# A change to a kernel

A Trainium2 kernel in Tile. Each change is traced through the code before it is run; then its result is given, and at the end why.

## The inputs

From the reference program:

~~~python
D_MODEL = 1024
BATCH = 1
SEQ = 512
DEPTH = 2
ROPE_THETA = 10000.0
QBLOCK = 128
NORM_EPS = 1e-6
NEG_INF = -1e30
MLA_HEADS = 8
MLA_Q_LORA = 384
MLA_KV_LORA = 256
MLA_NOPE = 64
MLA_ROPE = 32
MLA_V = 64
SWA_HEADS = 8
SWA_KV_HEADS = 2
SWA_HD = 64
SWA_WINDOW = 128
DIFF_HEADS = 4
DIFF_HD = 64
FOX_HEADS = 8
FOX_HD = 64
FORGET_BIAS_MEAN = 3.0
EVEN_WIDTH = MLA_HEADS * MLA_V + SWA_HEADS * SWA_HD
ODD_WIDTH = DIFF_HEADS * 2 * DIFF_HD + FOX_HEADS * FOX_HD
EVEN_SPLITS = [MLA_Q_LORA, MLA_KV_LORA, MLA_ROPE, SWA_HEADS * SWA_HD,
               SWA_KV_HEADS * SWA_HD, SWA_KV_HEADS * SWA_HD, EVEN_WIDTH]
ODD_SPLITS = [DIFF_HEADS * 2 * DIFF_HD, DIFF_HEADS * 2 * DIFF_HD, DIFF_HEADS * 2 * DIFF_HD,
              FOX_HEADS * FOX_HD, FOX_HEADS * FOX_HD, FOX_HEADS * FOX_HD, FOX_HEADS, ODD_WIDTH]
EVEN_IN = sum(EVEN_SPLITS)
ODD_IN = sum(ODD_SPLITS)
N_MIXERS = 2
CONV_WIDTH = 31
HGRN_HEADS = 8
HGRN_DK = D_MODEL // HGRN_HEADS
CHUNK = 64
D_FF = 4 * D_MODEL
def setup_inputs(seed=0):
    out = dict(first_inputs(seed))
    for name, value in second_inputs(seed + 1).items():
        if name != "x":
            out[name + "_2"] = value
    return out
def setup_inputs(seed=0):
    import zlib
    import numpy as np
    out = dict(_drawn_inputs(seed))
    spreads = {}
    factors = {'b_ada': 2.865,
     'g_pre': 4.902,
     'g_post': 6.233,
     'ev_q_norm': 8.0,
     'ev_kv_norm': 8.0,
     'ev_sinks': 8.0,
     'od_subln': 34.402,
     'norm1_g_2': 4.009,
     'ada_b_2': 2.728,
     'conv_dw_b_2': 21.962,
     'conv_ln_g_2': 5.139,
     'conv_ln_b_2': 43.147,
     'hgrn_lb_logits_2': 8.0,
     'hgrn_gn_g_2': 6.204,
     'norm2_g_2': 4.842}
    for name, (base, spread) in spreads.items():
        noise = np.random.default_rng([zlib.crc32(name.encode()), seed]).standard_normal(out[name].shape)
        drawn = base * np.exp(spread * noise) if base else spread * noise
        out[name] = __import__('jax').numpy.asarray(drawn.astype(out[name].dtype))
    for name, factor in factors.items():
        out[name] = (out[name] * factor).astype(out[name].dtype)
    return out
~~~

## The kernel

This version passes the check below. Parts that the changes do not touch are left out, as marked.

~~~python
import math
from contextlib import ExitStack, contextmanager
import numpy as np
import concourse.bass as bass
import concourse.tile as tile
from concourse import mybir
F32 = mybir.dt.float32
F32R = mybir.dt.float32r
I32 = mybir.dt.int32
AF = mybir.ActivationFunctionType
ALU = mybir.AluOpType
PSUM = bass.MemoryType.PSUM
P = 128
D = 1024
T = 512
NTB = T // P
KC = D // P
EPS = 1e-6
BIG = 1e30
TERMS = ((0, 0), (0, 1), (1, 0))
C_ID = 0
C_CM = 128
C_SM = C_CM + 512
C_CH = C_SM + 256
C_SH = C_CH + 256
C_CR = C_SH + 256
C_SR = C_CR + 128
C_OH = C_SR + 128
C_N = C_OH + 8
LEVELS = (1, 2, 4, 8, 16, 32, 64, 128, 256)
def rope_np(seq, dim):
    inv = (np.float32(1) / (np.float32(10000.0) ** (np.arange(0, dim, 2, dtype=np.float32) / np.float32(dim)))).astype(np.float32)
    ang = np.arange(seq, dtype=np.float32)[:, None] * inv[None, :]
    return np.cos(ang).astype(np.float32), np.sin(ang).astype(np.float32)
def constants():
# ... lines 36 to 40 left out
    c[:, C_SM:C_SM + P] = np.where(j > i, 0.0, BIG)
    c[:, C_SM + P:C_SM + 2 * P] = np.where(j <= i, 0.0, BIG)
    for dim, oc, os in ((64, C_CH, C_SH), (32, C_CR, C_SR)):
        co, si = rope_np(T, dim)
        c2 = np.concatenate([co, co], 1).reshape(NTB, P, dim)
        s2 = np.concatenate([-si, si], 1).reshape(NTB, P, dim)
        c[:, oc:oc + NTB * dim] = c2.transpose(1, 0, 2).reshape(P, -1)
        c[:, os:os + NTB * dim] = s2.transpose(1, 0, 2).reshape(P, -1)
    for h in range(8):
        c[:, C_OH + h] = (np.arange(P) % 32 == h).astype(np.float32)
    m = np.zeros((P, 7, P), np.int32)
    for n, h in enumerate(LEVELS[:7]):
        m[:, n, :] = ((i // (2 * h) == j // (2 * h)) & (i // h != j // h)).astype(np.int32)
    return c, m.reshape(P, 7 * P)
def cap(base, off, dims):
    return bass.AP(tensor=base.tensor, offset=base.offset + off, ap=[list(base.ap[0])] + [list(d) for d in dims])
class K:
    def __init__(self, tc, h, es):
        self.tc, self.nc, self.h = tc, tc.nc, h
        nc = self.nc
        pool = lambda name, bufs=1, **kw: es.enter_context(tc.tile_pool(name=name, bufs=bufs, **kw))
        self.cp = pool("cp")
        self.wp = pool("wp")
        self.ap_ = pool("ap")
        self.rp = pool("rp")
        self.sp = pool("sp")
        self.ps = pool("ps", space=PSUM)
        self.dp = pool("dp", space=bass.MemoryType.DRAM)
        self.n = 0
        self.alts, self.turn = {}, {}
        self.cst = self.cp.tile([P, C_N], F32, name="cst")
        nc.scalar.dma_start(out=self.cst, in_=h["cst"])
        self.ident = self.cst[:, C_ID:C_ID + P]
        self.ones = self.cp.tile([P, P], F32, name="ones")
        nc.vector.memset(self.ones, 1.0)
        self.mhalf = self.cp.tile([P, 1], F32, name="mhalf")
        nc.vector.memset(self.mhalf, -0.5)
    def nm(self, s):
        self.n += 1
        return f"{s}_{self.n}"
    def scope(self, **bufs):
        @contextmanager
        def f():
            with self.tc.tile_pool(name=self.nm("wk"), bufs=1, reuse_waits="tile") as p:
                old = (getattr(self, "t4", None), getattr(self, "bufs", None))
                self.t4, self.bufs = p, bufs
                yield p
                self.t4, self.bufs = old
        return f()
    def work(self, tag, shape, dt=F32):
        return self.t4.tile(shape, dt, tag=tag, name=self.nm(tag), bufs=self.bufs[tag])
    def psum(self, tag):
        alts = self.alts.get(tag)
        if alts:
            self.turn[tag] = self.turn.get(tag, -1) + 1
            tag = alts[self.turn[tag] % len(alts)]
        bufs = 2
        return self.ps.tile([P, 512], F32, tag=tag, name=self.nm(tag), bufs=bufs)
    def tmp(self, dt=F32):
        return self.work("t4", [P, 1024], dt)
    def small(self, n=1, bufs=24):
        return self.sp.tile([P, 8], F32, tag="sm", name=self.nm("sm"), bufs=bufs)[:, :n]
    def act_tiles(self):
        hi = self.ap_.tile([P, KC, T], F32R, tag="hTh", name=self.nm("hTh"), bufs=1)
        lo = self.ap_.tile([P, KC, T], F32R, tag="hTl", name=self.nm("hTl"), bufs=1)
        return hi, lo
    def split(self, hi, lo, src, scale=None):
        nc = self.nc
        if scale is None:
            nc.scalar.copy(out=hi, in_=src)
            nc.vector.tensor_tensor(out=lo, in0=src, in1=hi.bitcast(F32), op=ALU.subtract)
        else:
            nc.scalar.activation(out=hi, in_=src, func=AF.Copy if isinstance(scale, float) else AF.Identity, scale=scale)
            nc.vector.scalar_tensor_tensor(out=lo, in0=src, scalar=scale, in1=hi.bitcast(F32), op0=ALU.mult, op1=ALU.subtract)
    def mm3(self, out, lt, rt, start, stop):
        for n, (a, b) in enumerate(TERMS):
            self.nc.tensor.matmul(out, lhsT=lt[a], rhs=rt[b], start=start and n == 0, stop=stop and n == 2)
    def wgran(self, w, k0, nk, c0, cw):
        n = nk * cw
        raw = self.wp.tile([P, 1024], F32, tag="raw", name=self.nm("raw"), bufs=4)
        self.nc.sync.dma_start(
            out=raw[:, :n].rearrange("p (k c) -> p k c", c=cw),
            in_=w[k0 * P:(k0 + nk) * P, c0:c0 + cw].rearrange("(k p) c -> p k c", p=P))
        hl = self.wp.tile([P, 2, 1024], F32R, tag="hl", name=self.nm("hl"), bufs=5)
        self.split(hl[:, 0, :n], hl[:, 1, :n], raw[:, :n])
        return hl[:, :, :n].rearrange("p a (k c) -> p a k c", c=cw)
    def wload(self, w, c0, cw, kc, gk=None):
        gk = gk or max(1, 1024 // cw)
        gs = []
        for k0 in range(0, kc, gk):
            nk = min(gk, kc - k0)
            g = self.wgran(w, k0, nk, c0, cw)
            gs += [(g, k) for k in range(nk)]
        return gs
    def gemm_x(self, act, w, c0, cw, kc, evac, tag="mm", subs=None):
        gs = self.wload(w, c0, cw, kc)
        subs = subs or [(0, cw)]
        for tb in range(NTB):
# ... lines 139 to 146 left out
            evac(tb, outs if len(subs) > 1 else outs[0])
    def gemm_w(self, act, w, c0, cw, kc, evac, tag="mm"):
        gs = self.wload(w, c0, cw, kc)
        for m in range((cw + P - 1) // P):
            ps = self.psum(tag)
            mw = min(P, cw - m * P)
            for k in range(kc):
                g, j = gs[k]
                self.mm3(ps[:mw], [g[:, a, j, m * P:m * P + mw] for a in range(2)],
                         [a[:, k, :] for a in act], k == 0, k == kc - 1)
            evac(m, ps)
    def rstd(self, ss, n, cols=1):
        nc = self.nc
        r = self.small(cols)
        nc.gpsimd.tensor_scalar(out=r, in0=ss, scalar1=1.0 / n, scalar2=EPS, op0=ALU.mult, op1=ALU.add)
        r2 = self.small(cols)
        nc.gpsimd.tensor_tensor(out=r2, in0=r, in1=self.mhalf.to_broadcast([P, cols]) if cols > 1 else self.mhalf, op=ALU.pow)
        return r2
    def cond(self, c):
        nc = self.nc
        row = self.sp.tile([8, P], F32, tag="crow", name=self.nm("crow"), bufs=1)
        nc.scalar.dma_start(out=row, in_=c.rearrange("o (k p) -> (o k) p", p=P))
        ps = self.psum("tp")
        nc.tensor.transpose(ps[:, :8], row, self.ident[:8, :8])
        col = self.cp.tile([P, 8], F32, name=self.nm("ccol"))
        nc.scalar.activation(out=col, in_=ps[:, :8], func=AF.Silu)
        return col
    def ada(self, ccol, w, b, c0, kind, g=None):
        nc = self.nc
        row = self.dp.tile([D], F32, name=self.nm("row"))
        for half in range(2):
            o0 = c0 + half * 512
            ps = self.psum("mm")
            arow = self.rp.tile([1, 512], F32, tag="arow", name=self.nm("arow"), bufs=2)
            nc.sync.dma_start(out=arow, in_=b[o0:o0 + 512].unsqueeze(0))
            for gk in range(4):
                raw = self.wp.tile([P, 1024], F32, tag="raw", name=self.nm("raw"), bufs=4)
                nc.sync.dma_start(out=raw.rearrange("p (k c) -> p k c", c=512),
                                  in_=w[gk * 256:(gk + 1) * 256, o0:o0 + 512].rearrange("(k p) c -> p k c", p=P))
                for k in range(2):
                    kk = gk * 2 + k
                    for j in range(4):
                        nc.tensor.matmul(ps[32 * j:32 * j + 1, :P], lhsT=ccol[:, kk:kk + 1],
                                         rhs=raw[:, k * 512 + j * P:k * 512 + (j + 1) * P],
                                         start=kk == 0, stop=kk == 7, tile_position=(0, 32 * j))
            for j in range(4):
                nc.vector.tensor_tensor(out=arow[:, j * P:(j + 1) * P], in0=ps[32 * j:32 * j + 1, :P],
                                        in1=arow[:, j * P:(j + 1) * P], op=ALU.add)
            if g is not None:
                gr = self.tmp()[:1, :512]
                nc.sync.dma_start(out=gr, in_=g[half * 512:(half + 1) * 512].unsqueeze(0))
                nc.vector.scalar_tensor_tensor(out=arow, in0=arow, scalar=1.0 if kind == "scale" else 0.0, in1=gr,
                                               op0=ALU.add, op1=ALU.mult)
            nc.sync.dma_start(out=row[half * 512:(half + 1) * 512].unsqueeze(0), in_=arow)
        return row
    def spread(self, row):
        t = self.work("rows", [P, D])
        self.nc.sync.dma_start(out=t, in_=row.partition_broadcast(P))
        return t
    def sumsq(self, src, junk):
        ss = self.small()
        self.nc.scalar.activation(out=junk, in_=src, func=AF.Square, accum_out=ss)
        return ss
    def to_T(self, act, tb, h):
        nc = self.nc
        for half in range(2):
            ps = self.psum("tp")
            for j in range(4):
                nc.tensor.transpose(ps[:, j * P:(j + 1) * P], h[:, (4 * half + j) * P:(4 * half + j + 1) * P], self.ident)
            v = ps.rearrange("p (j t) -> p j t", t=P)
            sl = lambda a: a[:, 4 * half:4 * half + 4, tb * P:(tb + 1) * P]
            self.split(sl(act[0]), sl(act[1]), v)
    def prenorm(self, act, tb, x, S, B):
        nc = self.nc
        h = self.tmp()
        r = self.rstd(self.sumsq(x, h), D)
        nc.vector.scalar_tensor_tensor(out=h, in0=x, scalar=r, in1=S, op0=ALU.mult, op1=ALU.mult)
        nc.gpsimd.tensor_tensor(out=h, in0=h, in1=B, op=ALU.add)
        self.to_T(act, tb, h)
    def rope(self, out, src, tb, nh, dim, co, so):
        nc = self.nc
        half = dim // 2
        cs = self.cst[:, co + tb * dim:co + (tb + 1) * dim]
        sn = self.cst[:, so + tb * dim:so + (tb + 1) * dim]
        hs = src.ap[1][0] if len(src.ap) == 3 else dim
        swap = cap(src, half, [(hs, nh), (-half, 2), (1, half)])
        u = self.tmp()[:, :nh * dim]
        nc.vector.tensor_tensor(out=u.rearrange("p (n t h) -> p n t h", t=2, h=half), in0=swap,
                                in1=cap(sn, 0, [(0, nh), (half, 2), (1, half)]), op=ALU.mult)
        nc.vector.tensor_tensor(out=out, in0=src, in1=cap(cs, 0, [(0, nh), (1, dim)]), op=ALU.mult)
        nc.gpsimd.tensor_tensor(out=out, in0=out, in1=u.rearrange("p (n d) -> p n d", d=dim), op=ALU.add)
    def softmax(self, ps, n, mask, init=BIG, sink=None, norm=True):
        nc = self.nc
        s = p = self.work("s", [P, 512])[:, :n]
        mn, sm, r = self.small(), self.small(), self.small()
        nc.vector.tensor_tensor_reduce(out=s, in0=ps[:, :n], in1=mask, scale=1.0, scalar=init,
# ... lines 243 to 255 left out
    def p_T(self, p, nb):
        ps = self.psum("tp")
        for b in range(nb):
            self.nc.tensor.transpose(ps[:, b * P:(b + 1) * P], p[:, b * P:(b + 1) * P], self.ident)
        t = self.work("pt", [P, 1024], F32R)
        hi, lo = t[:, :nb * P], t[:, 512:512 + nb * P]
        self.split(hi, lo, ps[:, :nb * P])
        return hi, lo
    def heads_T(self, src, n, sel, scale=None, tag="b4"):
        ps = self.psum("tp")
        for tb in range(NTB):
            self.nc.tensor.transpose(ps[:n, tb * P:(tb + 1) * P], sel(src, tb), self.ident)
        t = self.b4()
        self.split(t[:n, 0], t[:n, 1], ps[:n], scale)
        return t
    def b4(self):
        return self.work("b4", [P, 2, T], F32R)
    def pv(self, out, V, vc, vw, pts, q0, b0, nb):
        for b in range(nb):
            self.mm3(out[:vw, q0:q0 + P], [V[b0 + b][:, a, vc:vc + vw] for a in range(2)],
                     [p[:, b * P:(b + 1) * P] for p in pts], b == 0, b == nb - 1)
    def scores(self, rows, q, k, qb, k0, n, extra=None):
        ps = self.psum("sc")
        self.mm3(ps[:, :n], [q[rows, a, qb * P:(qb + 1) * P] for a in range(2)],
                 [k[rows, a, k0:k0 + n] for a in range(2)], True, extra is None)
        if extra is not None:
            A, Bh = extra
            self.nc.tensor.matmul(ps[:, :n], lhsT=A[:, qb * P:(qb + 1) * P], rhs=Bh[:, k0:k0 + n], start=False, stop=True)
        return ps
    def gate_chunk(self, ps, oc):
        nc = self.nc
        t = self.tmp()
        th, sg = t[:, :512], t[:, 512:]
        nc.scalar.activation(out=th, in_=ps, func=AF.Tanh, scale=0.5)
        nc.vector.scalar_tensor_tensor(out=sg, in0=th, scalar=1.0, in1=ps, op0=ALU.add, op1=ALU.mult)
        nc.vector.scalar_tensor_tensor(out=oc, in0=oc, scalar=0.5, in1=sg, op0=ALU.mult, op1=ALU.mult)
    def vec_cols(self):
        nc, h = self.nc, self.h
        rows = self.sp.tile([64, P], F32, tag="vrow", name="vrow", bufs=1)
        self.vc = self.cp.tile([P, 64], F32, name="vcols")
# ... lines 296 to 303 left out
        ps = self.psum("tp")
        nc.tensor.transpose(ps[:, :r], rows[:r], self.ident[:r, :r])
        nc.vector.tensor_copy(out=self.vc[:, :r], in_=ps[:, :r])
    def vcol(self, key, i):
        o = self.vo[key] + i
        return self.vc[:, o:o + 1]
    def out_first(self, o, w, xsrc, xdst, GG, S, B, act_out):
        nc = self.nc
        oT = self.act_tiles()
        for c in range(KC):
            self.split(oT[0][:, c], oT[1][:, c], o[:, c])
        ys, sss = {}, {}
        def ev0(tb, ps):
            y = self.tmp()
            ys[tb] = y
            sss[tb] = self.sumsq(ps, y[:, 512:])
            nc.scalar.copy(out=y[:, :512], in_=ps)
        self.gemm_x(oT, w, 0, 512, KC, ev0)
        nxt = {}
        def ev1(tb, ps):
            y = ys[tb]
            x = self.tmp()
            nc.scalar.dma_start(out=x, in_=xsrc[tb * P:(tb + 1) * P, :])
            s1 = self.sumsq(ps, y[:, 512:])
            ss = self.small()
            nc.vector.tensor_tensor(out=ss, in0=s1, in1=sss[tb], op=ALU.add)
            r = self.rstd(ss, D)
            nc.vector.scalar_tensor_tensor(out=y[:, 512:], in0=ps, scalar=r, in1=GG[:, 512:], op0=ALU.mult, op1=ALU.mult)
            nc.vector.scalar_tensor_tensor(out=y[:, :512], in0=y[:, :512], scalar=r, in1=GG[:, :512], op0=ALU.mult, op1=ALU.mult)
            nc.vector.tensor_tensor(out=x, in0=x, in1=y, op=ALU.add)
            nc.scalar.dma_start(out=xdst[tb * P:(tb + 1) * P, :], in_=x)
            nxt[tb] = x
            if tb == 0:
                nxt["act"] = act_out()
            self.prenorm(nxt["act"], tb, x, S, B)
        self.gemm_x(oT, w, 512, 512, KC, ev1)
        return nxt["act"]
    def even(self, act):
        nc, h = self.nc, self.h
        w = h["ev_w_in"][0]
        qk = self.dp.tile([T, 8, 192], F32, name="qk_e")
        sqd = self.dp.tile([T, 10, 64], F32, name="sq_e")
        lat = {}
        def ev_cq(tb, ps):
            t = self.tmp()
            lat[tb] = t
            ss = self.sumsq(ps[:, :384], t[:, :384])
            r = self.rstd(ss, 384)
            nc.scalar.activation(out=t[:, :384], in_=ps[:, :384], func=AF.Identity, scale=r)
        self.gemm_x(act, w, 0, 384, KC, ev_cq)
        def ev_ckv(tb, ps):
            t = lat[tb]
            ss = self.sumsq(ps[:, :256], t[:, 384:640])
            r = self.rstd(ss, 256)
            nc.scalar.activation(out=t[:, 384:640], in_=ps[:, :256], func=AF.Identity, scale=r)
            kr = t[:, 640:672]
            self.rope(kr.rearrange("p (n d) -> p n d", n=1), ps[:, 256:288].rearrange("p (n d) -> p n d", n=1), tb, 1, 32, C_CR, C_SR)
            nc.scalar.dma_start(out=qk[tb * P:(tb + 1) * P, :, 160:192], in_=cap(kr, 0, [(0, 8), (1, 32)]))
# ... lines 362 to 370 left out
            def __init__(self, ts, a):
                self.ts, self.a = ts, a
            def __getitem__(self, ix):
                _, k, t = ix
                return self.ts[k][:, self.a, t]
        V = [self.work("V", [P, 2, 512], F32R) for _ in range(NTB)]
        def ev_q(tb, pss):
            t = self.tmp()
            for g in range(2):
                v = pss[g][:, :384].rearrange("p (n d) -> p n d", d=96)
                tv = t[:, g * 384:(g + 1) * 384].rearrange("p (n d) -> p n d", d=96)
                nc.scalar.copy(out=tv[:, :, 0:64], in_=v[:, :, 0:64])
                self.rope(tv[:, :, 64:96], v[:, :, 64:96], tb, 4, 32, C_CR, C_SR)
            nc.scalar.dma_start(out=qk[tb * P:(tb + 1) * P, :, 0:96], in_=t[:, :768].rearrange("p (n d) -> p n d", d=96))
        self.gemm_x([L(cT[:3], 0), L(cT[:3], 1)], h["ev_w_uq"][0], 0, 768, 3, ev_q, subs=[(0, 384), (384, 384)])
        def ev_kv(tb, pss):
            t = self.tmp()
            for g in range(2):
                v = pss[g].rearrange("p (n d) -> p n d", d=128)
                nc.scalar.copy(out=t[:, g * 256:(g + 1) * 256].rearrange("p (n d) -> p n d", d=64), in_=v[:, :, 0:64])
                sl = lambda a: V[tb][:, a, g * 256:(g + 1) * 256].rearrange("p (n d) -> p n d", d=64)
                self.split(sl(0), sl(1), v[:, :, 64:128])
            nc.scalar.dma_start(out=qk[tb * P:(tb + 1) * P, :, 96:160], in_=t[:, :512].rearrange("p (n d) -> p n d", d=64))
        self.gemm_x([L(cT[3:], 0), L(cT[3:], 1)], h["ev_w_ukv"][0], 0, 1024, 2, ev_kv, subs=[(0, 512), (512, 512)])
        def ev_sq(tb, ps):
            t = self.tmp()[:, :512]
            self.rope(t.rearrange("p (n d) -> p n d", d=64), ps.rearrange("p (n d) -> p n d", d=64), tb, 8, 64, C_CH, C_SH)
            nc.scalar.dma_start(out=sqd[tb * P:(tb + 1) * P, 0:8, :], in_=t.rearrange("p (n d) -> p n d", d=64))
        SV = self.work("SV", [P, 2, NTB, P], F32R)
        def ev_sk(tb, ps):
            t = self.tmp()[:, :128]
            self.rope(t.rearrange("p (n d) -> p n d", d=64), ps[:, :128].rearrange("p (n d) -> p n d", d=64), tb, 2, 64, C_CH, C_SH)
            nc.scalar.dma_start(out=sqd[tb * P:(tb + 1) * P, 8:10, :], in_=t.rearrange("p (n d) -> p n d", d=64))
            self.split(SV[:, 0, tb], SV[:, 1, tb], ps[:, 128:256])
# ... lines 405 to 419 left out
        def gate(c, cw=256):
            def e(m, ps):
                self.gate_chunk(ps, o[:, c + m, :])
            self.gemm_w(act, w, 1440 + c * P, cw, KC, e)
# ... lines 424 to 465 left out
    def odd(self, act):
        nc, h = self.nc, self.h
        w = h["od_w_in"][0]
        dqk = self.dp.tile([T, 2, 512], F32, name="dqk")
        lam_init = 0.8 - 0.6 * math.exp(-0.3 * 1)
        def ev_rope(i):
            def e(tb, ps):
                t = self.tmp()[:, :512]
                self.rope(t.rearrange("p (n d) -> p n d", d=64), ps.rearrange("p (n d) -> p n d", d=64), tb, 8, 64, C_CH, C_SH)
                nc.scalar.dma_start(out=dqk[tb * P:(tb + 1) * P, i, :], in_=t)
            return e
        def ev_v(V):
            def e(tb, ps):
                V.append(self.work("V", [P, 2, 512], F32R))
                self.split(V[tb][:, 0], V[tb][:, 1], ps)
            return e
        lp = self.work("lp", [1, 4, 64], F32)
# ... lines 483 to 491 left out
        nlam = self.cp.tile([P, 1], F32, name="nlam")
        nc.gpsimd.partition_broadcast(nlam, nl[:1])
        sub = self.cp.tile([P, 1], F32, name="sub")
# ... lines 495 to 497 left out
        V = []
        self.gemm_x(act, w, 1024, 512, KC, ev_v(V))
        o = self.otile()
        A = self.work("foxA", [P, T], F32R)
# ... lines 502 to 550 left out
        def gate(c):
            def e(m, ps):
                self.gate_chunk(ps, o[:, c + m, :])
            self.gemm_w(act, w, 3080 + c * P, 256, KC, e)
# ... lines 555 to 567 left out
        def fqk(p2):
            res = [None] * 4
            def e(base, scale):
                def f(m, ps):
                    t = self.b4()
                    self.split(t[:, 0], t[:, 1], ps, scale)
                    res[base + m] = t
                return f
            self.gemm_w(act, w, 1536 + p2 * 256, 256, KC, e(0, -0.125))
            self.gemm_w(act, w, 2048 + p2 * 256, 256, KC, e(2, None))
            return res
# ... lines 579 to 594 left out
        return o
    def headnorm(self, out, pv, gcol):
        nc = self.nc
        t = self.tmp()
        nc.scalar.activation(out=t[:, :512], in_=pv, func=AF.Square)
        ps = self.psum("mm")
        nc.tensor.matmul(ps, lhsT=self.ones, rhs=t[:, :512], start=True, stop=True)
        l = t[:, 512:]
        nc.scalar.activation(out=l, in_=ps, func=AF.Ln, scale=1.0 / P, bias=self.epsc)
        nc.scalar.activation(out=l, in_=l, func=AF.Exp, scale=-0.5)
        nc.vector.scalar_tensor_tensor(out=out, in0=pv, scalar=gcol, in1=l, op0=ALU.mult, op1=ALU.mult)
    def acc_x(self, xr, G):
        nc = self.nc
        def make(n):
            def e(tb, ps):
                t = self.tmp()[:, :512]
                nc.vector.tensor_tensor(out=t, in0=ps, in1=G[:, n * 512:(n + 1) * 512], op=ALU.mult)
                xs = xr[tb][:, n * 512:(n + 1) * 512]
                nc.gpsimd.tensor_tensor(out=xs, in0=xs, in1=t, op=ALU.add)
            return e
        return make
    def mlp(self, act, w1, w2, xr, G, last):
        nc = self.nc
        mk = self.acc_x(xr, G)
        for q in range(4):
            hid = []
            def ev(m, ps):
                t = self.tmp()
                r, a = t[:, :512], t[:, 512:]
                nc.scalar.activation(out=r, in_=ps, func=AF.Relu)
                nc.gpsimd.tensor_tensor(out=a, in0=r, in1=r, op=ALU.mult)
                hl = self.work("hid", [P, 2, T], F32R)
                self.split(hl[:, 0], hl[:, 1], a)
                hid.append(hl)
# ... lines 629 to 631 left out
                def __init__(self, a):
                    self.a = a
                def __getitem__(self, ix):
                    _, k, t = ix
                    return hid[k][:, self.a, t]
# ... lines 637 to 641 left out
    def conv(self, act):
# ... lines 643 to 654 left out
            def ev_a(m, ps):
                pa[m] = self.tmp()
                nc.scalar.copy(out=pa[m][:, :512], in_=ps)
            self.gemm_w(act, w, c * P, 256, KC, ev_a)
            def ev_g(m, ps):
                t = pa[m]
                nc.scalar.activation(out=t[:, 512:], in_=ps, func=AF.Sigmoid)
                u = self.work("u", [P, T + 30], F32)
                nc.gpsimd.memset(u[:, :15], 0.0)
                nc.gpsimd.memset(u[:, T + 15:], 0.0)
                nc.gpsimd.tensor_tensor(out=u[:, 15:T + 15], in0=t[:, :512], in1=t[:, 512:], op=ALU.mult)
                cc = c + m
                yc = y[cc]
                nc.vector.tensor_scalar(out=yc, in0=u[:, 0:T], scalar1=dw[:, cc, 0:1], scalar2=self.vcol("conv_dw_b_2", cc),
                                        op0=ALU.mult, op1=ALU.add)
                for j in range(1, 31):
                    nc.vector.scalar_tensor_tensor(out=yc, in0=u[:, j:j + T], scalar=dw[:, cc, j:j + 1], in1=yc,
                                                   op0=ALU.mult, op1=ALU.add)
# ... lines 673 to 675 left out
        for tb in range(NTB):
            st = self.small(12 // 2 * 1, bufs=24) if False else self.sp.tile([P, 2, 6], F32, tag="bst", name=self.nm("bst"), bufs=2)
# ... lines 678 to 703 left out
    def otile(self):
        return self.xp.tile([P, KC, T], F32, tag="o", name=self.nm("o"), bufs=1)
    def olist(self):
        ts = [self.xp.tile([P, 2, T], F32, tag="xr", name=self.nm("ol"), bufs=4) for _ in range(4)]
        return [ts[c // 2][:, c % 2] for c in range(KC)]
    def hgrn(self, act):
        nc, h = self.nc, self.h
        w = h["hgrn_w_in_2"][0]
        masks = self.work("masks", [P, 7, P], I32)
        nc.scalar.dma_start(out=masks, in_=h["cmask"].rearrange("p (n k) -> p n k", k=P))
        l0 = self.vo["hgrn_lb_logits_2"]
        lo0, lo1 = self.vc[:, l0:l0 + 8], self.vc[:, l0 + 8:l0 + 16]
        lbt = self.cp.tile([P, 4, 8], F32, name="lbt")
# ... lines 717 to 727 left out
        om = self.cp.tile([P, 8], F32, name="om")
        nc.vector.tensor_scalar(out=om, in0=lb, scalar1=-1.0, scalar2=1.0, op0=ALU.mult, op1=ALU.add)
        o = self.olist()
        V = []
        def vload(g):
            V.clear()
            def e(tb, ps):
                V.append(self.work("V", [P, 2, 256], F32R))
                self.split(V[tb][:, 0], V[tb][:, 1], ps[:, :256])
            self.gemm_x(act, w, 3072 + g * 256, 256, KC, e)
        def head(hd):
            lbc, omc = lb[:, hd:hd + 1], om[:, hd:hd + 1]
            X = self.work("X", [P, 4, T], F32)
            F = self.tmp().rearrange("p (i t) -> p i t", i=2)
            tq = self.tmp()
            q, kk = tq[:, :512], tq[:, 512:]
            def ev_q(m, ps):
                nc.scalar.activation(out=kk, in_=ps, func=AF.Sigmoid)
                nc.vector.tensor_tensor(out=q, in0=ps, in1=kk, op=ALU.mult)
            def ev_z(i):
                def e(m, ps):
                    nc.scalar.activation(out=F[:, i], in_=ps, func=AF.Sigmoid)
                    nc.scalar.activation(out=X[:, 3 - i], in_=ps, func=AF.Sigmoid, scale=-1.0)
                    nc.vector.tensor_scalar(out=F[:, i], in0=F[:, i], scalar1=omc, scalar2=lbc, op0=ALU.mult, op1=ALU.add)
                return e
            self.gemm_w(act, w, hd * P, P, KC, ev_q)
            self.gemm_w(act, w, 1024 + hd * P, P, KC, ev_z(0))
            self.gemm_w(act, w, 2048 + hd * P, P, KC, ev_z(1))
            nc.vector.tensor_scalar(out=X[:, 2:4], in0=X[:, 2:4], scalar1=omc, scalar2=None, op0=ALU.mult)
            nc.vector.tensor_tensor(out=X[:, 0], in0=q, in1=F[:, 1], op=ALU.mult)
            nc.vector.tensor_tensor(out=X[:, 1], in0=q, in1=F[:, 0], op=ALU.mult)
            nc.gpsimd.tensor_tensor(out=kk, in0=X[:, 2], in1=X[:, 3], op=ALU.add)
            AT = self.work("AT", [P, 2, NTB, T], F32R)
            Ad = self.work("Ad", [P, T], F32)
            def operands(qs, ks):
                r = []
                for s in (qs, ks):
                    t = self.tmp(F32R)
                    hi, lo = t[:, :512], t[:, 512:]
                    if len(s.ap) == 4:
                        v = lambda a: a.rearrange("p (b two h) -> p b two h", two=2, h=s.ap[3][1])
                        nc.scalar.copy(out=v(hi), in_=s)
                        nc.vector.tensor_tensor(out=v(lo), in0=s, in1=v(hi.bitcast(F32)), op=ALU.subtract)
                    else:
                        self.split(hi, lo, s)
                    r.append((hi, lo))
                return r
            def prod(out, ops, s0, t0, tn):
                (qh, ql), (kh, kl) = ops
                s_, t_ = slice(s0, s0 + P), slice(t0, t0 + tn)
                self.mm3(out, [kh[:, s_], kl[:, s_]], [qh[:, t_], ql[:, t_]], True, True)
            def blocks(ops, f=lambda b: b):
                ps = self.psum("sc")
                for b in range(NTB):
                    prod(ps[:, b * P:(b + 1) * P], ops, b * P, f(b) * P, P)
                return ps
            nc.scalar.copy(out=Ad, in_=blocks(operands(q, kk)))
            Tt, tw = F, T
            for n, hh in enumerate(LEVELS):
                nb = T // (2 * hh)
                qs = cap(X[:, 0], 0, [(2 * hh, nb), (T + hh, 2), (1, hh)])
                ks = cap(X[:, 3], 0, [(2 * hh, nb), (hh - T, 2), (1, hh)])
                ops = operands(qs, ks)
                if hh < P:
                    ps = blocks(ops)
                    nc.vector.copy_predicated(out=Ad.rearrange("p (b k) -> p b k", k=P),
                                              mask=cap(masks[:, n], 0, [(0, NTB), (1, P)]),
                                              data=ps.rearrange("p (b k) -> p b k", k=P))
                elif hh == P:
                    ps = blocks(ops, lambda b: b ^ 1)
                    self.split(*[cap(AT[:, a], P, [(2 * (T + P), 2), (T - P, 2), (1, P)]) for a in range(2)],
                               ps.rearrange("p (i j k) -> p i j k", i=2, k=P))
                else:
                    for i in range(2):
                        ps = self.psum("sc")
                        for j in range(2):
                            prod(ps[:, j * 256:(j + 1) * 256], ops, (2 * i + j) * P, 256 * (1 - i), 256)
                        self.split(*[cap(AT[:, a], 2 * T * i + 256 * (1 - i), [(T, 2), (1, 256)]) for a in range(2)],
                                   ps.rearrange("p (j k) -> p j k", k=256))
                if hh < 256:
                    lt = cap(Tt, 0, [(Tt.ap[1][0], 2), (2, nb), (0, hh)])
                    xr = cap(X[:, 1], hh, [(T, 2), (2 * hh, nb), (1, hh)])
                    nc.vector.tensor_tensor(out=xr, in0=xr, in1=lt, op=ALU.mult)
                    rt = cap(Tt, Tt.ap[1][0] + 1, [(-Tt.ap[1][0], 2), (2, nb), (0, hh)])
                    xl = cap(X[:, 0], 0, [(3 * T, 2), (2 * hh, nb), (1, hh)])
                    nc.gpsimd.tensor_tensor(out=xl, in0=xl, in1=rt, op=ALU.mult)
                    Tn = self.work("Tt", [P, 2, 256], F32)
                    nw = tw // 2
                    nc.gpsimd.tensor_tensor(out=Tn[:, :, :nw], in0=cap(Tt, 0, [(Tt.ap[1][0], 2), (2, nw)]),
                                            in1=cap(Tt, 1, [(Tt.ap[1][0], 2), (2, nw)]), op=ALU.mult)
                    Tt, tw = Tn, nw
            self.split(*[cap(AT[:, a], 0, [(T + P, NTB), (1, P)]) for a in range(2)], Ad.rearrange("p (b k) -> p b k", k=P))
            pv = self.psum("pv")
            vc = (hd % 2) * P
            for sb in range(NTB):
                self.mm3(pv, [V[sb][:, a, vc:vc + P] for a in range(2)], [AT[:, a, sb] for a in range(2)], sb == 0, sb == NTB - 1)
            self.headnorm(o[hd], pv, self.vcol("hgrn_gn_g_2", hd))
            def ev_g(m, ps):
                t = self.tmp()
                sg, gs = t[:, :512], t[:, 512:]
                nc.scalar.activation(out=sg, in_=ps, func=AF.Sigmoid)
                nc.vector.tensor_tensor(out=gs, in0=ps, in1=sg, op=ALU.mult)
                nc.gpsimd.tensor_tensor(out=o[hd], in0=o[hd], in1=gs, op=ALU.mult)
# ... lines 831 to 836 left out
def build(tc, h, upto=99):
    nc = tc.nc
    with ExitStack() as es:
        k = K(tc, h, es)
        k.epsc = k.cp.tile([P, 1], F32, name="epsc")
        nc.vector.memset(k.epsc, EPS)
        x_in = h["x"][0]
        out = h["out"][0]
        x1 = k.dp.tile([T, D], F32, name="x1")
        x2 = k.dp.tile([T, D], F32, name="x2")
        x4 = k.dp.tile([T, D], F32, name="x4")
        wa, ba = h["w_ada"], h["b_ada"]
        wa2, ba2 = h["ada_w_2"], h["ada_b_2"]
        with k.scope(t4=10, rows=2):
# ... lines 851 to 861 left out
            k.nsink = k.cp.tile([P, 8], F32, name="nsink")
# ... lines 863 to 865 left out
            S, B = k.spread(rS), k.spread(rB)
# ... lines 867 to 869 left out
        def first(i, mixer, act, xsrc, xdst, wout, **bufs):
            with tc.tile_pool(name="xp", bufs=1, reuse_waits="tile") as k.xp:
                with k.scope(**bufs):
                    o = mixer(act)
                    rows = [k.ada(cc, wa[i], ba[i], 2048, "gatepost", h["g_post"][i])]
                    if i == 0:
                        rows += [k.ada(cc, wa[1], ba[1], 1024, "scale", h["g_pre"][1]),
                                 k.ada(cc, wa[1], ba[1], 0, "shift")]
                    else:
                        rows += [k.ada(cc2, wa2[0], ba2[0], 1024, "scale", h["norm1_g_2"][0]),
                                 k.ada(cc2, wa2[0], ba2[0], 0, "shift")]
                with k.scope(t4=12, rows=3):
                    GG, S, B = [k.spread(r) for r in rows]
                    return k.out_first(o, wout, xsrc, xdst, GG, S, B, k.act_tiles)
        act = first(0, k.even, act, x_in, out if upto == 1 else x1, h["ev_w_out"][0], t4=5, s=6, pt=4, b4=5, V=4, SV=1)
        if upto == 1:
            return
        act = first(1, k.odd, act, x1, out if upto == 2 else x2, h["od_w_out"][0], t4=4, s=6, pt=4, b4=5, V=4, foxA=1, foxB=1, foxBh=2, lp=1)
        if upto == 2:
            return
        def second(i, act, mixer, xsrc, **bufs):
            with k.scope(**bufs):
                o = mixer(act)
                rows = [k.ada(cc2, wa2[i], ba2[i], 2048, "gate"),
                        k.ada(cc2, wa2[i], ba2[i], 4096, "scale", h["norm2_g_2"][i]),
                        k.ada(cc2, wa2[i], ba2[i], 3072, "shift")]
            with k.scope(t4=12, rows=3):
                G, S, B = [k.spread(r) for r in rows]
                if i == 0:
                    oT = o
                else:
                    oT = k.act_tiles()
                    for c in range(KC):
                        k.split(oT[0][:, c], oT[1][:, c], o[c])
                xr = []
                for tb in range(NTB):
                    t = k.xp.tile([P, D], F32, tag="xr", name=k.nm("xr"), bufs=4)
                    nc.scalar.dma_start(out=t, in_=xsrc[tb * P:(tb + 1) * P, :])
                    xr.append(t)
                mk = k.acc_x(xr, G)
                w = h["conv_w_out_2" if i == 0 else "hgrn_w_out_2"][0]
                st = {}
                def fin(tb, ps):
                    mk(1)(tb, ps)
                    if tb == 0:
                        st["act"] = k.act_tiles()
                    k.prenorm(st["act"], tb, xr[tb], S, B)
                k.gemm_x(oT, w, 0, 512, KC, mk(0))
                k.gemm_x(oT, w, 512, 512, KC, fin)
            return st["act"], xr
        with tc.tile_pool(name="xp", bufs=1, reuse_waits="tile") as k.xp:
# ... lines 921 to 925 left out
            with k.scope(t4=7, hid=11, rows=3):
# ... lines 927 to 929 left out
                G, S, B = [k.spread(r) for r in rows]
                st = {}
                def last(tb):
                    nc.scalar.dma_start(out=(out if upto == 4 else x4)[tb * P:(tb + 1) * P, :], in_=xr[tb])
                    if tb == 0:
                        st["act"] = k.act_tiles()
                    k.prenorm(st["act"], tb, xr[tb], S, B)
                k.mlp(act, h["mlp_w1_2"][0], h["mlp_w2_2"][0], xr, G, last)
                act = st["act"]
            if upto == 4:
                return
        with tc.tile_pool(name="xp", bufs=1, reuse_waits="tile") as k.xp:
            act, xr = second(1, act, k.hgrn, x4, t4=9, masks=1, V=4, X=2, AT=1, Ad=2, Tt=2)
            if upto == 5:
                for tb in range(NTB):
                    nc.sync.dma_start(out=out[tb * P:(tb + 1) * P, :], in_=xr[tb])
                return
            with k.scope(t4=7, hid=11, rows=3):
                G = k.spread(k.ada(cc2, wa2[1], ba2[1], 5120, "gate"))
                fg = k.spread(h["final_g_2"])
                def last(tb):
                    t = k.tmp()
                    r = k.rstd(k.sumsq(xr[tb], t), D)
                    nc.vector.scalar_tensor_tensor(out=t, in0=xr[tb], scalar=r, in1=fg, op0=ALU.mult, op1=ALU.mult)
                    nc.scalar.dma_start(out=out[tb * P:(tb + 1) * P, :], in_=t)
                k.mlp(act, h["mlp_w1_2"][1], h["mlp_w2_2"][1], xr, G, last)
_INS = ["x", "c", "w_ada", "b_ada", "g_pre", "g_post", "ev_w_in", "ev_q_norm", "ev_kv_norm", "ev_w_uq", "ev_w_ukv",
# ... lines 957 to 960 left out
def kernel(**inputs):
# ... lines 962 to 966 left out
    for name in _INS + ["cst", "cmask"]:
# ... lines 968 to 970 left out
        args[name] = nc.dram_tensor(key, a.shape, mybir.dt.from_np(a.dtype), kind="ExternalInput").ap()
    args["out"] = nc.dram_tensor("out_0_dram", (1, T, D), F32, kind="ExternalOutput").ap()
# ... lines 973 to 977 left out
~~~

## The check

Each version is built for the chip and then run in the instruction-level simulator with its race detector on. The run must end, and the outputs must be finite and agree with the reference within bounds. A version can fail by a data race, a semaphore race, a deadlock, NaN or inf, wrong values, a read of memory that it has not written, or a refusal by the build. The simulator fills memory that was never written with NaN and refuses most reads of bytes that still belong to an earlier tile. Tile gives a tile its slot at its first write; tiles of one tag take their slots in the order in which the code first writes them, while other ready work may be reordered; a deadlock over slots is found when the kernel is built. The race detector takes semaphore waits and drains, with what follows from them, as order. Queue order serves between TensorE's matmuls and transposes, except in the row-tile case below; on another engine it does not order a compute instruction's write after an earlier compute instruction's read, whatever the distance. It also counts as data races, when nothing orders them, two engines on one PSUM bank and 32-partition quadrant, reads included; two matmuls from different row tiles of one tiling mode into one bank and quadrant; and two Pool instructions in which different Q7 cores both read or both write the same 16 partitions, the cores being counted from each operand's start partition. A wait on an engine's compute instruction covers its earlier compute instructions. Most reads of SBUF or PSUM bytes last written under another tensor's name are refused, padding included.

## Change 1, to the kernel above

~~~diff
--- before.py
+++ after.py
@@ -6,7 +6,7 @@
 from concourse import mybir
 F32 = mybir.dt.float32
 F32R = mybir.dt.float32r
-I32 = mybir.dt.int32
+U8 = mybir.dt.uint8
 AF = mybir.ActivationFunctionType
 ALU = mybir.AluOpType
 PSUM = bass.MemoryType.PSUM
@@ -48,9 +48,9 @@
         c[:, os:os + NTB * dim] = s2.transpose(1, 0, 2).reshape(P, -1)
     for h in range(8):
         c[:, C_OH + h] = (np.arange(P) % 32 == h).astype(np.float32)
-    m = np.zeros((P, 7, P), np.int32)
+    m = np.zeros((P, 7, P), np.uint8)
     for n, h in enumerate(LEVELS[:7]):
-        m[:, n, :] = ((i // (2 * h) == j // (2 * h)) & (i // h != j // h)).astype(np.int32)
+        m[:, n, :] = ((i // (2 * h) == j // (2 * h)) & (i // h != j // h)).astype(np.uint8)
     return c, m.reshape(P, 7 * P)
 def cap(base, off, dims):
     return bass.AP(tensor=base.tensor, offset=base.offset + off, ap=[list(base.ap[0])] + [list(d) for d in dims])
@@ -67,7 +67,7 @@
         self.ps = pool("ps", space=PSUM)
         self.dp = pool("dp", space=bass.MemoryType.DRAM)
         self.n = 0
-        self.alts, self.turn = {}, {}
+        self.alts, self.turn = {"hn": ["tq"], "lv": ["sc", "tp"]}, {}
         self.cst = self.cp.tile([P, C_N], F32, name="cst")
         nc.scalar.dma_start(out=self.cst, in_=h["cst"])
         self.ident = self.cst[:, C_ID:C_ID + P]
@@ -94,7 +94,7 @@
         if alts:
             self.turn[tag] = self.turn.get(tag, -1) + 1
             tag = alts[self.turn[tag] % len(alts)]
-        bufs = 2
+        bufs = {"mm": 2, "sc": 2, "tp": 2, "pv": 1, "tq": 1}[tag]
         return self.ps.tile([P, 512], F32, tag=tag, name=self.nm(tag), bufs=bufs)
     def tmp(self, dt=F32):
         return self.work("t4", [P, 1024], dt)
@@ -262,7 +262,7 @@
         self.split(hi, lo, ps[:, :nb * P])
         return hi, lo
     def heads_T(self, src, n, sel, scale=None, tag="b4"):
-        ps = self.psum("tp")
+        ps = self.psum("tq")
         for tb in range(NTB):
             self.nc.tensor.transpose(ps[:n, tb * P:(tb + 1) * P], sel(src, tb), self.ident)
         t = self.b4()
@@ -284,7 +284,7 @@
         return ps
     def gate_chunk(self, ps, oc):
         nc = self.nc
-        t = self.tmp()
+        t = self.work("gt", [P, 1024])
         th, sg = t[:, :512], t[:, 512:]
         nc.scalar.activation(out=th, in_=ps, func=AF.Tanh, scale=0.5)
         nc.vector.scalar_tensor_tensor(out=sg, in0=th, scalar=1.0, in1=ps, op0=ALU.add, op1=ALU.mult)
@@ -595,9 +595,9 @@
         return o
     def headnorm(self, out, pv, gcol):
         nc = self.nc
-        t = self.tmp()
+        t = self.work("hn", [P, 1024])
         nc.scalar.activation(out=t[:, :512], in_=pv, func=AF.Square)
-        ps = self.psum("mm")
+        ps = self.psum("hn")
         nc.tensor.matmul(ps, lhsT=self.ones, rhs=t[:, :512], start=True, stop=True)
         l = t[:, 512:]
         nc.scalar.activation(out=l, in_=ps, func=AF.Ln, scale=1.0 / P, bias=self.epsc)
@@ -709,7 +709,7 @@
     def hgrn(self, act):
         nc, h = self.nc, self.h
         w = h["hgrn_w_in_2"][0]
-        masks = self.work("masks", [P, 7, P], I32)
+        masks = self.work("masks", [P, 7, P], U8)
         nc.scalar.dma_start(out=masks, in_=h["cmask"].rearrange("p (n k) -> p n k", k=P))
         l0 = self.vo["hgrn_lb_logits_2"]
         lo0, lo1 = self.vc[:, l0:l0 + 8], self.vc[:, l0 + 8:l0 + 16]
@@ -738,9 +738,8 @@
         def head(hd):
             lbc, omc = lb[:, hd:hd + 1], om[:, hd:hd + 1]
             X = self.work("X", [P, 4, T], F32)
-            F = self.tmp().rearrange("p (i t) -> p i t", i=2)
-            tq = self.tmp()
-            q, kk = tq[:, :512], tq[:, 512:]
+            F = self.work("F", [P, 2, T])
+            q, kk = X[:, 0], X[:, 1]
             def ev_q(m, ps):
                 nc.scalar.activation(out=kk, in_=ps, func=AF.Sigmoid)
                 nc.vector.tensor_tensor(out=q, in0=ps, in1=kk, op=ALU.mult)
@@ -754,15 +753,13 @@
             self.gemm_w(act, w, 1024 + hd * P, P, KC, ev_z(0))
             self.gemm_w(act, w, 2048 + hd * P, P, KC, ev_z(1))
             nc.vector.tensor_scalar(out=X[:, 2:4], in0=X[:, 2:4], scalar1=omc, scalar2=None, op0=ALU.mult)
-            nc.vector.tensor_tensor(out=X[:, 0], in0=q, in1=F[:, 1], op=ALU.mult)
-            nc.vector.tensor_tensor(out=X[:, 1], in0=q, in1=F[:, 0], op=ALU.mult)
             nc.gpsimd.tensor_tensor(out=kk, in0=X[:, 2], in1=X[:, 3], op=ALU.add)
             AT = self.work("AT", [P, 2, NTB, T], F32R)
             Ad = self.work("Ad", [P, T], F32)
             def operands(qs, ks):
                 r = []
                 for s in (qs, ks):
-                    t = self.tmp(F32R)
+                    t = self.work("op", [P, 1024], F32R)
                     hi, lo = t[:, :512], t[:, 512:]
                     if len(s.ap) == 4:
                         v = lambda a: a.rearrange("p (b two h) -> p b two h", two=2, h=s.ap[3][1])
@@ -777,11 +774,13 @@
                 s_, t_ = slice(s0, s0 + P), slice(t0, t0 + tn)
                 self.mm3(out, [kh[:, s_], kl[:, s_]], [qh[:, t_], ql[:, t_]], True, True)
             def blocks(ops, f=lambda b: b):
-                ps = self.psum("sc")
+                ps = self.psum("lv")
                 for b in range(NTB):
                     prod(ps[:, b * P:(b + 1) * P], ops, b * P, f(b) * P, P)
                 return ps
             nc.scalar.copy(out=Ad, in_=blocks(operands(q, kk)))
+            nc.vector.tensor_tensor(out=X[:, 1], in0=q, in1=F[:, 0], op=ALU.mult)
+            nc.vector.tensor_tensor(out=X[:, 0], in0=q, in1=F[:, 1], op=ALU.mult)
             Tt, tw = F, T
             for n, hh in enumerate(LEVELS):
                 nb = T // (2 * hh)
@@ -799,7 +798,7 @@
                                ps.rearrange("p (i j k) -> p i j k", i=2, k=P))
                 else:
                     for i in range(2):
-                        ps = self.psum("sc")
+                        ps = self.psum("lv")
                         for j in range(2):
                             prod(ps[:, j * 256:(j + 1) * 256], ops, (2 * i + j) * P, 256 * (1 - i), 256)
                         self.split(*[cap(AT[:, a], 2 * T * i + 256 * (1 - i), [(T, 2), (1, 256)]) for a in range(2)],
@@ -823,7 +822,7 @@
                 self.mm3(pv, [V[sb][:, a, vc:vc + P] for a in range(2)], [AT[:, a, sb] for a in range(2)], sb == 0, sb == NTB - 1)
             self.headnorm(o[hd], pv, self.vcol("hgrn_gn_g_2", hd))
             def ev_g(m, ps):
-                t = self.tmp()
+                t = self.work("gt", [P, 1024])
                 sg, gs = t[:, :512], t[:, 512:]
                 nc.scalar.activation(out=sg, in_=ps, func=AF.Sigmoid)
                 nc.vector.tensor_tensor(out=gs, in0=ps, in1=sg, op=ALU.mult)
@@ -881,10 +880,10 @@
                 with k.scope(t4=12, rows=3):
                     GG, S, B = [k.spread(r) for r in rows]
                     return k.out_first(o, wout, xsrc, xdst, GG, S, B, k.act_tiles)
-        act = first(0, k.even, act, x_in, out if upto == 1 else x1, h["ev_w_out"][0], t4=5, s=6, pt=4, b4=5, V=4, SV=1)
+        act = first(0, k.even, act, x_in, out if upto == 1 else x1, h["ev_w_out"][0], t4=4, gt=1, s=6, pt=4, b4=5, V=4, SV=1)
         if upto == 1:
             return
-        act = first(1, k.odd, act, x1, out if upto == 2 else x2, h["od_w_out"][0], t4=4, s=6, pt=4, b4=5, V=4, foxA=1, foxB=1, foxBh=2, lp=1)
+        act = first(1, k.odd, act, x1, out if upto == 2 else x2, h["od_w_out"][0], t4=3, gt=1, hn=1, s=6, pt=4, b4=4, V=4, foxA=1, foxB=1, foxBh=2, lp=1)
         if upto == 2:
             return
         def second(i, act, mixer, xsrc, **bufs):
@@ -939,7 +938,7 @@
             if upto == 4:
                 return
         with tc.tile_pool(name="xp", bufs=1, reuse_waits="tile") as k.xp:
-            act, xr = second(1, act, k.hgrn, x4, t4=9, masks=1, V=4, X=2, AT=1, Ad=2, Tt=2)
+            act, xr = second(1, act, k.hgrn, x4, masks=1, V=6, X=2, F=2, op=6, hn=1, gt=1, AT=1, Ad=1, Tt=2, t4=1)
             if upto == 5:
                 for tb in range(NTB):
                     nc.sync.dma_start(out=out[tb * P:(tb + 1) * P, :], in_=xr[tb])
~~~

### Trace

1. The diff, hunk by hunk.
- `I32` becomes `U8`, and the host mask array becomes uint8, still `[P, 7*P]`.
- `alts` gains `"hn": ["tq"]` and `"lv": ["sc", "tp"]`. PSUM bufs become a dictionary: mm 2, sc 2, tp 2, pv 1, tq 1.
- `heads_T` takes PSUM tag `tq`.
- `gate_chunk` and hgrn's `ev_g` take work tag `gt`.
- `headnorm` takes work tag `hn` and PSUM tag `hn`, which resolves to `tq`.
- The `masks` tile becomes U8.
- `F` gets its own tag. `q, kk` become `X[:, 0], X[:, 1]`. The two products with F move after the first `blocks`, in reversed order. `operands` uses tag `op`, and the level products use `lv`.
- Buffer counts change for even, odd and hgrn.

2. PSUM. Each tile is `[P, 512]` F32, which is 2048 bytes or one bank. 2+2+2+1+1 = 8 banks, the limit. Before, the visible tags mm, sc, tp and pv had 2 each, also 8. The lookup `[tag]` runs after the alternation. The first `lv` gives turn 0, so `sc`, then `tp`, then `sc`. `hn` always gives `tq`. Every printed tag is a key, so no printed call misses.

3. Does the single `tq` or `pv` block itself in hgrn? A head takes `pv`, and its four `mm3` calls fill it. `headnorm` then squares it into `hn`, takes `tq`, and reads `tq` with Ln. The last `scalar_tensor_tensor` reads `pv` and `l`. No holder of `tq` needs another `tq`, and the next head's `pv` follows that read. This closes for hgrn. For diff, fox, mla and `swa_pair` the lines are left out, so how many `pv` tiles they hold at once is not decided here.

4. `q` and `kk` in `X`. `ev_q` writes `kk = X[:, 1]` with the sigmoid of ps, then `q = X[:, 0] = ps * kk`. `ev_z` writes `X[:, 3]`, then `X[:, 2]`. The Pool add then overwrites `X[:, 1]` with the sum of rows 2 and 3. The sigmoid there has already been consumed by the multiply, and that write-after-read is one Tile tracks. `operands(q, kk)` reads both: each has two AP dims, so `len(s.ap) == 4` is false and the split branch runs. All rows are written before they are read.

5. The moved products. Does the in-place form destroy `q` early? First `X[:, 1] = q * F[:, 0]`, while `X[:, 0]` still holds q. Then `X[:, 0] = q * F[:, 1]`, with output and input at the same elements. In the opposite order the second product would have been wrong, but this order gives the old values. `kk` is last read by `operands`, before its overwrite.

6. Levels. At hh=1, nb=256: `qs` takes `X[:, 0]` at offset 0 and `X[:, 1]` at 1, as before. `Tt = F` is a tile rather than a rearranged view, yet `cap(Tt, ...)` and `Tt.ap[1][0]` were already applied to the `Tn` tile. The stride is 512 either way. At hh=16, `tw` has halved to 32. At hh=128, `Tn` holds 2 entries per direction. At hh=256 there is no update. Values are unchanged.

7. Slots. `operands` takes two `op` tiles, and 6 slots cover three calls. `X`, `F` and `Tt` keep 2. `Ad=1`: the next head's `Ad` waits for the split into `AT`, which waits on nothing later. `V=6`: each group takes 4, and the next group's third tile waits for the previous group's heads, which are earlier work. `t4=1` serves `gr` in `ada`, one live at a time. Nothing cycles in the printed lines.

8. U8 mask. `copy_predicated` on VectorE reads the mask from SBUF at one byte per element. `data` is the single PSUM tensor input, and a 1-byte operand may start anywhere. The DRAM tensor takes its dtype from numpy and the tile is U8, so the DMA does not cast. The Trainium skill does not give the mask dtypes of this instruction; nothing found objects to uint8.

9. Odd scope: t4 drops by 4096 bytes, b4 by 4096, and gt and hn add 4096 each: net 0. Even: t4 drops by 4096 and gt adds 4096: net 0.

10. Hgrn scope, per partition, before: t4 9×4096=36864, masks 3584, V 4×2048=8192, X 16384, AT 16384, Ad 4096, Tt 4096, sum 89600. After: masks 896, V 12288, X 16384, F 8192, op 24576, hn 4096, gt 4096, AT 16384, Ad 2048, Tt 4096, t4 4096, sum 97152. Growth is 7552 bytes. Is there room?

11. Pools open at that time.
- wp: raw 4×4096 and hl 5×8192 = 57344.
- ap: two `[P, 8, 512]` tiles = 32768.
- rp: 2×2048 = 4096.
- xp: xr 4×4096 = 16384.
- sp: 24×32 + 512 + 512 + 2×64 = 1920.
- cp: cst 1672×4 = 6688, ones 512, vcols 256, lbt 128, and eight small columns (mhalf, two ccol, epsc, nsink, nlam, sub, om) at 32 = 256, sum 7840.

The fixed part is 120352. This is a lower bound, since left-out lines may add tiles.

12. Before: 120352 + 89600 = 209952. After: 120352 + 97152 = 217504. "SBUF — State Buffer" in the Trainium skill puts the usable space at about 208 KiB, 212992 bytes: 224 KiB less the 16 KiB descriptor scratch. The old version fits with 3040 to spare; the new one is over by 4512.

13. Is the limit consistent with the passing code? Even: t4 20480, s 12288, pt 16384, b4 20480, V 16384, SV 4096, sum 90112. With xp's `o` of 16384 in place of `xr`, and the same rest, the total is near 210464, just under 212992. Can an item of the new sum vanish? `raw`, `hl`, `hTh` and `hTl` belong to pools opened in `K.__init__` and held to the end. `xp` stays open around `second`. All hgrn tags are written: `t4` through `ada` with `norm2_g_2`, the rest in `head`. None can be dropped. The overflow stands, even without sp and small columns: 217504 − 1920 − 256 = 215328, still above.

14. Weighing. The arithmetic of the reordered head holds and PSUM is exactly full. The SBUF total of the hgrn scope exceeds the usable size on every schedule, and it is met at allocation, before any run. Single `pv` and `tq` slots in the left-out attention lines are only a possible deadlock. The forecast is a build refusal for lack of SBUF space. What remains uncertain is the exact limit, which is stated only approximately.

Verdict before the run: the build refuses it (chance of passing: 20 in 100).

### Result

The version was refused by the build.

~~~text
ValueError: Not enough space for pool "wk_2309" with 94.875 kb per partition, max_allocated=0 in MemoryType.SB. There was 90.3125 kb per partition left
  Pool allocated at kernel.py:84
  line 973, in kernel: build(tc, args)
  line 838, in build: with ExitStack() as es:
~~~

## Trying a fix

Steps 10 and 12 found it: 97152 bytes are the message's 94.875 kb, against 90.3125 kb (92480 bytes) left, so 4672 must go. `op=4` frees 8192 and still double-buffers the pairs. Separately, `t4=4` leaves `rope`'s `u` no slot beside four `lat` tiles; `gt` can hold it.

~~~diff
--- before.py
+++ after.py
@@ -231,5 +231,5 @@
         hs = src.ap[1][0] if len(src.ap) == 3 else dim
         swap = cap(src, half, [(hs, nh), (-half, 2), (1, half)])
-        u = self.tmp()[:, :nh * dim]
+        u = self.work("gt", [P, 1024])[:, :nh * dim]
         nc.vector.tensor_tensor(out=u.rearrange("p (n t h) -> p n t h", t=2, h=half), in0=swap,
                                 in1=cap(sn, 0, [(0, nh), (half, 2), (1, half)]), op=ALU.mult)
@@ -939,5 +939,5 @@
                 return
         with tc.tile_pool(name="xp", bufs=1, reuse_waits="tile") as k.xp:
-            act, xr = second(1, act, k.hgrn, x4, masks=1, V=6, X=2, F=2, op=6, hn=1, gt=1, AT=1, Ad=1, Tt=2, t4=1)
+            act, xr = second(1, act, k.hgrn, x4, masks=1, V=6, X=2, F=2, op=4, hn=1, gt=1, AT=1, Ad=1, Tt=2, t4=1)
             if upto == 5:
                 for tb in range(NTB):
~~~

The hgrn scope becomes 88960 bytes, 3520 below the limit; each `operands` pair is released by its matmuls. `rope` runs only where `gt=1` exists, and its `u` is consumed before another `gt` tile is needed, so the four `lat` tiles no longer block it. No pool grows. What remains is the single `pv` and `tq` slots, `t4=3` and `b4=4` in left-out attention lines, which could still deadlock. Chance of passing: 72 in 100.

The patched version passed the check.

The run confirms that the hgrn pool now fits and that the whole version passes; it was not run on a chip. The patch cures the overflow, giving up the third `operands` pair in flight. No run tested the `rope` edit alone, so its need rests on reading printed lines; it confines every `u` to the single `gt` slot. Fewer `V` slots and one fewer `op` slot would also have fitted.

## Why change 1 failed

The rule that decides is the build's: a pool must fit, per partition, in what the open pools leave, whatever the schedule. The order of magnitude agrees with the usable space on the SBUF page of the Trainium skill. Before the change the same scope asked for 89600 bytes, because `F`, the operands and the headnorm and gate temporaries shared the nine `t4` slots.

On a chip. The build refuses this version, so no program exists and nothing reaches a chip.

The trace in hindsight. Steps 10 to 12 decided it; the total of step 10 is exactly the reported pool size. Step 12, "over by 4512", is false: 97152 − 92480 = 4672. Its "3040 to spare" is false too: 92480 − 89600 = 2880. Both come from setting the fixed sum of step 11, 120352, against 212992, a figure stated only approximately; with that fixed sum the message implies 212832, or 160 less.

Step 13, "the rest in `head`", is false for two tags: `masks` is taken in the body of `hgrn` and `V` in `vload`. Both are still used, so the conclusion stands. Step 7 says that `X`, `F` and `Tt` "keep 2", which is false for `F`: before the change it came from `t4` and had no tag of its own.

"Nothing cycles in the printed lines", also in step 7, overlooks `even`: with `t4=4`, `ev_cq` fills four `lat` tiles that `ev_ckv` still uses, and `rope` then asks for a fifth. That is a reading of the code; no run isolated it. The result settles that the pool did not fit; the message gives the space left, not the limit itself. The attention slots of step 3 rested on left-out lines; the patched version keeps the single `pv` and `tq` and passes, so they do not deadlock there.

To carry over. When a change gives temporaries their own tags and alters buffer counts, add up slot bytes times bufs for the whole scope and the pools still open, since savings on single tiles can be outweighed by new slots.
